# A change to a kernel

A Trainium2 kernel in Tile for eight cores. Each change is traced through the code before it is run; then its result is given, and at the end why.

## The inputs

From the reference program:

~~~python
D_MODEL = 1024
BATCH = 1
SEQ = 512
DEPTH = 1
CHUNK = 128
MLP_GROUPS = 8
MLP_GROUP_DIM = 128
MLP_WIDTH = MLP_GROUPS * MLP_GROUP_DIM
WINDOW = 128
N_Q_HEADS = 16
N_KV_HEADS = 2
HEAD_DIM = 64
Q_PER_KV = N_Q_HEADS // N_KV_HEADS
ATTN_WIDTH = N_Q_HEADS * HEAD_DIM
KV_WIDTH = N_KV_HEADS * HEAD_DIM
N_BRANCHES = 2
SPLITS = (2 * MLP_WIDTH,
          2 * MLP_WIDTH + ATTN_WIDTH,
          2 * MLP_WIDTH + ATTN_WIDTH + KV_WIDTH,
          2 * MLP_WIDTH + ATTN_WIDTH + 2 * KV_WIDTH)
IN_COLS = 2 * MLP_WIDTH + ATTN_WIDTH + 2 * KV_WIDTH + N_BRANCHES * D_MODEL
PEER_HEADS = 8
PEER_NKEYS = 128
PEER_EXPERTS = PEER_NKEYS * PEER_NKEYS
PEER_TOPK = 16
PEER_QDIM = 256
PEER_HALF = PEER_QDIM // 2
PEER_BLOCK = 128
ALPHA = (2.0 * DEPTH) ** 0.25
BETA = (8.0 * DEPTH) ** -0.25
LN_EPS = 1e-5
N_MOD = 6
kernel_name = 'hybrid_gmlp_swa_peer_block'
_drawn_inputs = setup_float32
def setup_float32(seed: int = 0) -> dict:
    key = jax.random.key(0)
    ks = jax.random.split(key, 24)
    nrm = lambda k, shape, s: jax.random.normal(k, shape, jnp.float32) * s
    L, D = DEPTH, D_MODEL
    return {
        'x': nrm(ks[0], (BATCH, SEQ, D), 1.0),
        'c': nrm(ks[1], (BATCH, D), 1.0),
        'w_ada': nrm(ks[2], (L, D, N_MOD * D), 0.1 * D ** -0.5),
        'b_ada': nrm(ks[3], (L, N_MOD * D), 0.02),
        'w_in': nrm(ks[4], (L, D, IN_COLS), D ** -0.5),
        'lnv_g': 1.0 + nrm(ks[5], (L, MLP_WIDTH), 0.02),
        'lnv_b': nrm(ks[6], (L, MLP_WIDTH), 0.02),
        'w_spatial': nrm(ks[7], (L, MLP_GROUPS, CHUNK, CHUNK), CHUNK ** -0.5),
        'b_spatial': 1.0 + nrm(ks[8], (L, MLP_GROUPS, CHUNK), 0.1),
        'attn_sinks': nrm(ks[9], (L, N_Q_HEADS), 0.5),
        'w_proj_a': nrm(ks[10], (L, MLP_WIDTH, D), BETA * MLP_WIDTH ** -0.5),
        'w_proj_b': nrm(ks[11], (L, ATTN_WIDTH, D), BETA * ATTN_WIDTH ** -0.5),
        'w_out': nrm(ks[12], (L, D, D), BETA * D ** -0.5),
        'ln1_g': 1.0 + nrm(ks[13], (L, D), 0.02),
        'ln1_b': nrm(ks[14], (L, D), 0.02),
        'w_pq': nrm(ks[15], (L, D, PEER_HEADS * PEER_QDIM), D ** -0.5),
        'sub_keys1': nrm(ks[16], (L, PEER_HEADS, PEER_NKEYS, PEER_HALF), PEER_HALF ** -0.5),
        'sub_keys2': nrm(ks[17], (L, PEER_HEADS, PEER_NKEYS, PEER_HALF), PEER_HALF ** -0.5),
        'peer_u': nrm(ks[18], (L, PEER_EXPERTS, D), D ** -0.5),
        'peer_v': nrm(ks[19], (L, PEER_EXPERTS, D), BETA * PEER_HEADS ** -0.5),
        'ln2_g': 1.0 + nrm(ks[20], (L, D), 0.02),
        'ln2_b': nrm(ks[21], (L, D), 0.02),
    }
def setup_float32(seed=0):
    import zlib
    import numpy as np
    out = dict(_drawn_inputs(seed))
    spreads = {}
    factors = {'b_ada': 3.206,
     'lnv_g': 33.676,
     'lnv_b': 32.658,
     'b_spatial': 4.131,
     'attn_sinks': 152.515,
     'ln2_g': 25.683,
     'ln2_b': 23.953,
     'w_proj_b': 3.41}
    for name, (base, spread) in spreads.items():
        noise = np.random.default_rng([zlib.crc32(name.encode()), seed]).standard_normal(out[name].shape)
        drawn = base * np.exp(spread * noise) if base else spread * noise
        out[name] = __import__('jax').numpy.asarray(drawn.astype(out[name].dtype))
    for name, factor in factors.items():
        out[name] = (out[name] * factor).astype(out[name].dtype)
    return out
def setup_inputs():
    return {k: jnp.asarray(v).astype(jnp.bfloat16) for k, v in setup_float32(0).items()}
~~~

## The kernel

This version passes the check below. Parts that the changes do not touch are left out, as marked.

~~~python
from concourse import mybir
import concourse.bass as bass
BF = mybir.dt.bfloat16
F32 = mybir.dt.float32
I32 = mybir.dt.int32
ALU = mybir.AluOpType
ACT = mybir.ActivationFunctionType
AX = mybir.AxisListType
ET = mybir.EngineType
ALPHA = 2.0 ** 0.25
EPS = 1e-5
CORES = ("core_a", "core_b", "hbm")
GROUPS = [list(range(8))]
def input_shard_spec():
    return {
        "peer_u": (None, CORES, None),
        "peer_v": (None, CORES, None),
        "w_pq": (None, None, CORES),
        "w_proj_a": (None, None, CORES),
        "w_proj_b": (None, None, CORES),
        "w_out": (None, CORES, None),
        "sub_keys1": (None, CORES, None, None),
# ... lines 23 to 29 left out
def kernel(tc, ins, outs):
    with tc.tile_pool(name="keep", bufs=1) as keep, \
            tc.tile_pool(name="ps", bufs=8, space=bass.MemoryType.PSUM) as psp, \
            tc.manual_schedule(engines={ET.PE, ET.DVE, ET.Activation, ET.Pool, ET.SP}):
        _body(tc, ins, outs[0], keep, psp)
def _body(tc, ins, out, keep, psp):
    nc = tc.nc
    V, A, P, T, S = nc.vector, nc.scalar, nc.gpsimd, nc.tensor, nc.sync
    pid = nc.sync.partition_id()
    def kt(shape, dt, name):
        return keep.tile(shape, dt, name=name)
    work_cm = tc.tile_pool(name="work", bufs=2)
    work = work_cm.__enter__()
    p1_cm = tc.tile_pool(name="p1", bufs=1)
    p1 = p1_cm.__enter__()
    def kp(shape, dt, name, tag=None):
        return p1.tile(shape, dt, name=name, tag=tag or name)
    def wt(shape, dt, name, bufs=2):
        return work.tile(shape, dt, name=name, bufs=bufs)
    def bank(name="b"):
        return psp.tile([128, 512], F32, name=name, tag="b")
    def bankb(name="b"):
        return psp.tile([128, 1024], BF, name=name, tag="b")
    bulk = []
    def ld(dst, src, depth=3, after=None):
        i = S.dma_start(out=dst, in_=src)
        deps = [after] if after is not None else []
        if len(bulk) >= depth:
            deps.append(bulk[-depth])
        for x in deps:
            tc.add_manual_dep(i.ins, x.ins.name,
                              mybir.DependencyInfo(mybir.DependencyClass.Sync, mybir.DependencyReason.DATA),
                              reason="few loads in flight")
        bulk.append(i)
    h2e = kt([128, 8, 512], BF, "h2e")
    mod1e = kt([128, 8, 2], F32, "mod1e")
    mod2e = kt([128, 8, 4], F32, "mod2e")
    vste = kt([128, 8, 8], F32, "vste")
    aR = kt([128, 8, 512], BF, "aR")
    oR = [kt([128, 8, 128], BF, f"oR{n}") for n in range(4)]
    Mr = [kt([128, 1024], BF, f"Mr{n}") for n in range(4)]
    Lr = [kt([16, 3, 8, 16], BF, f"Lr{q}") for q in range(4)]
    Gd = [kt([128, 8, 256], BF, f"Gd{q}") for q in range(4)]
    Pr = [kt([128, 1024], BF, f"Pr{q}") for q in range(3)]
    Pr3 = [kt([128, 512], BF, f"Pr3{h}") for h in range(2)]
    Yr = [kt([128, 1024], BF, f"Yr{q}") for q in range(4)]
# ... lines 76 to 78 left out
    S.dma_start(out=crow[:], in_=ins["c"][0].rearrange("(k p) -> k p", p=128))
    ada1 = kp([128, 8, 256], BF, "ada1", "t4")
    S.dma_start(out=ada1[:], in_=w_ada[:, :, bass.ds(pid * 256, 256)])
    brow1 = kp([1, 256], BF, "brow1")
    S.dma_start(out=brow1[:], in_=ins["b_ada"][:, bass.ds(pid * 256, 256)])
# ... lines 84 to 86 left out
        S.dma_start(out=xn[:, n, :], in_=xr[:, n, :])
# ... lines 88 to 90 left out
    wg = [win[:, :, 576:704], win[:, :, 704:832]]
    hot = kp([128, 512], BF, "hot")
    V.memset(hot[:], 0.0)
    ident = kt([128, 128], BF, "ident")
    P.memset(ident[:], 1.0)
    P.affine_select(out=ident[:], in_=ident[:], pattern=[[-1, 128]], compare_op=ALU.is_equal, fill=0.0, base=0,
                    channel_multiplier=1)
    one = kt([1, 128], BF, "one")
    P.memset(one[:], 1.0)
    gate = kp([1, 8], BF, "gate")
    cc_cm = tc.collective(replica_groups=GROUPS, sems=30, shared_outs=[
        t[:] for t in [h2e, mod1e, mod2e, vste, aR] + oR + Mr + Lr + Gd + Pr + Pr3 + Yr])
    cc = cc_cm.__enter__()
    sems = iter(cc.sems)
    ngate = [0]
    def xchg(dst, src, gated=False, **kw):
        sem = next(sems)
        cc.remote_dma_broadcast_einops(dst, src, remote_sem=sem, **kw)
        cc.wait_inc(sem, 16, acquire=[dst])
        if gated:
            ngate[0] += 1
            return P.memset(gate[0:1, ngate[0]:ngate[0] + 1], 0.0)
    def warm(n):
        b = bank()
        for _ in range(n):
            T.matmul(b[:], lhsT=hot[:, 0:128], rhs=hot[:], start=True, stop=True)
    dmy = kp([1, 8], F32, "dmy")
# ... lines 118 to 122 left out
    V.scalar_tensor_tensor(out=cs2[:], in0=th[:], scalar=1.0, in1=crow[:], op0=ALU.add, op1=ALU.mult)
    csr = wt([8, 128], BF, "csr")
    V.tensor_scalar(out=csr[:], in0=cs2[:], scalar1=0.5, scalar2=None, op0=ALU.mult)
# ... lines 126 to 128 left out
    V.tensor_copy(out=cs[:], in_=b[:, 0:8])
    warm(1)
    def modcols(ada, brow, n, dst):
        b = bank()
        for j in range(n):
            for k in range(8):
                T.matmul(b[:, j:j + 1], lhsT=ada[:, k, j * 128:(j + 1) * 128], rhs=cs[:, k:k + 1],
                         start=(k == 0), stop=False)
            T.matmul(b[:, j:j + 1], lhsT=brow[0:1, j * 128:(j + 1) * 128], rhs=one[0:1, 0:1], start=False, stop=True)
        V.tensor_copy(out=dst, in_=b[:, 0:n])
# ... lines 139 to 147 left out
    S.dma_start(out=snk[:], in_=ins["attn_sinks"][0:1, :].to_broadcast([128, 2]))
    wsn = kp([128, 128], BF, "wsn")
    S.dma_start(out=wsn[:], in_=ins["w_spatial"][0, 0])
    bsr = kp([1, 128], BF, "bsr")
    S.dma_start(out=bsr[:], in_=ins["b_spatial"][0])
    lvg = kp([128, 1], BF, "lvg")
    S.dma_start(out=lvg[:], in_=ins["lnv_g"][0].unsqueeze(1), allow_slow_non_contiguous=True)
    lvb = kp([128, 128], BF, "lvb")
    S.dma_start(out=lvb[:], in_=ins["lnv_b"][0:1, :].to_broadcast([128, 128]))
    ld(wva, w_in[:, :, bass.ds(kvo + 3200, 64)])
    qz = [kp([128, 512], BF, "qz0"), kp([128, 512], BF, "qz1")]
    P.memset(qz[0][64:128, :], 0.0)
    P.memset(qz[1][0:64, :], 0.0)
    maskb = kt([128, 256], BF, "maskb")
    P.memset(maskb[:], 0.0)
    P.affine_select(out=maskb[:], in_=maskb[:], pattern=[[-1, 256]], compare_op=ALU.is_ge, fill=-1e30, base=128,
                    channel_multiplier=1)
    P.affine_select(out=maskb[:], in_=maskb[:], pattern=[[1, 256]], compare_op=ALU.is_ge, fill=-1e30, base=-1,
                    channel_multiplier=-1)
    mhalf = kt([128, 8], F32, "mhalf")
    P.memset(mhalf[:], -0.5)
    iot = kt([128, 128, 16], BF, "iot")
    ioi = kt([128, 256], I32, "ioi")
    sel = kt([128, 16], BF, "sel")
    selq = kt([128, 4, 64], BF, "selq")
    with nc.allow_low_precision("0/1 values"):
        V.tensor_reduce(out=sel[:], in_=ident[:].rearrange("p (r q) -> p q r", r=8), axis=AX.X, op=ALU.add)
    V.memset(selq[:], 0.0)
    for n in range(4):
        V.tensor_copy(out=selq[:, n, n * 16:(n + 1) * 16], in_=sel[:])
# ... lines 178 to 186 left out
    V.tensor_scalar(out=sc1p[:].rearrange("p (r j) -> p r j", j=2), in0=mod1e[:, 4:8, :], scalar1=1.0,
                    scalar2=None, op0=ALU.add)
    warm(6)
    for k in (0, 6, 1, 2, 4, 3, 5, 7):
        src = tb[k // 2][:, (k % 2) * 512:(k % 2 + 1) * 512]
# ... lines 192 to 197 left out
    P.affine_select(out=wsm[:], in_=wsn[:], pattern=[[-1, 128]], compare_op=ALU.is_ge, fill=0.0, base=0,
                    channel_multiplier=1)
# ... lines 200 to 207 left out
        V.bn_stats(out=bs6[:], in_=vg[:, n])
        V.bn_aggr(out=vst[:, n], in_=bs6[:])
    gv = xchg(vste[:], vst[:].rearrange("p n s -> p (n s)"), True, repeat="R p f -> S p R f")
    ld(wg[0], w_in[:, :, bass.ds(pid * 128 + 3328, 128)], 3, gv)
    ld(wg[1], w_in[:, :, bass.ds(pid * 128 + 4352, 128)])
    brow2 = kp([1, 512], BF, "brow2")
    S.dma_start(out=brow2[:], in_=ins["b_ada"][:, bass.ds(pid * 512 + 2048, 512)])
    ada2 = kp([128, 8, 512], BF, "ada2", "t8")
    ld(ada2[:, 0:4], w_ada[:, 0:4, bass.ds(pid * 512 + 2048, 512)])
    ld(ada2[:, 4:8], w_ada[:, 4:8, bass.ds(pid * 512 + 2048, 512)])
    l1t = kp([16, 128], BF, "l1t")
    wpa = kp([128, 8, 128], BF, "wpa")
    wpb = kp([128, 8, 128], BF, "wpb")
    wor = kp([128, 1024], BF, "wor")
    xo = kp([64, 1024], BF, "xo")
    wpq = kp([128, 8, 256], BF, "wpq", "t4")
    skn = kp([128, 2, 128], BF, "skn")
    pu = ins["peer_u"][0].rearrange("(i p) d -> p i d", p=128)
    uTs = kt([128, 16, 1024], BF, "uTs")
    def ldu(lo, hi, after=None):
        for i in range(lo, hi):
            ld(uTs[:, i], pu[:, i, :], 2, after if i == lo else None)
    def ldrest(after):
        S.dma_start(out=l1t[0:8, :], in_=ins["ln1_g"][0].rearrange("(k p) -> k p", p=128))
        S.dma_start(out=l1t[8:16, :], in_=ins["ln1_b"][0].rearrange("(k p) -> k p", p=128))
# ... lines 233 to 239 left out
        S.dma_start(out=skn[:, 0], in_=ins["sub_keys1"][0, 0])
        S.dma_start(out=skn[:, 1], in_=ins["sub_keys2"][0, 0])
        ldu(0, 4)
    P.iota(iot[:], [[1, 128], [0, 16]], base=0, channel_multiplier=0, allow_small_or_imprecise_dtypes=True)
    P.iota(ioi[:], [[0, 2], [1, 128]], base=0, channel_multiplier=0)
    def projT(w):
        b = bank()
        for k in range(8):
            T.matmul(b[:], lhsT=w[:, k, :], rhs=hT[:, k, :], start=(k == 0), stop=(k == 7))
        return b
# ... lines 250 to 252 left out
    A.copy(out=wsT[:], in_=b[:, 0:128])
# ... lines 254 to 257 left out
    V.tensor_copy(out=wk[:, :, 64:128], in_=wk[:, :, 0:64])
# ... lines 259 to 262 left out
    A.copy(out=xb[:], in_=xp[:, 0:128])
# ... lines 264 to 266 left out
    V.tensor_tensor(out=sq[:], in0=vv4[:, :, :, 0], in1=vv4[:, :, :, 0], op=ALU.mult)
    mean = wt([128, 4], F32, "mean")
    V.tensor_reduce(out=mean[:], in_=vv4[:, :, :, 0].rearrange("p r n -> p n r"), axis=AX.X, op=ALU.add)
    V.tensor_tensor(out=sq[:], in0=sq[:], in1=vv4[:, :, :, 1], op=ALU.add)
    V.tensor_scalar(out=mean[:], in0=mean[:], scalar1=0.125, scalar2=None, op0=ALU.mult)
    ex2 = wt([128, 4], F32, "ex2")
    V.tensor_reduce(out=ex2[:], in_=sq[:].rearrange("p r n -> p n r"), axis=AX.X, op=ALU.add)
    msq = wt([128, 4], F32, "msq")
    V.tensor_tensor(out=msq[:], in0=mean[:], in1=mean[:], op=ALU.mult)
    var = wt([128, 4], F32, "var")
    V.scalar_tensor_tensor(out=var[:], in0=ex2[:], scalar=0.125, in1=msq[:], op0=ALU.mult, op1=ALU.subtract)
    V.tensor_scalar(out=var[:], in0=var[:], scalar1=EPS, scalar2=EPS, op0=ALU.add, op1=ALU.max)
    rst = wt([128, 4], F32, "rst")
    P.tensor_tensor(out=rst[:], in0=var[:], in1=mhalf[:, 0:4], op=ALU.pow)
    nsnk = kp([128, 2], F32, "nsnk")
    V.tensor_scalar(out=nsnk[:], in0=snk[:], scalar1=-1.0, scalar2=None, op0=ALU.mult)
    lvgf = kp([128, 1], F32, "lvgf")
    V.tensor_copy(out=lvgf[:], in_=lvg[:])
    V.tensor_scalar(out=qz[0][0:64, :], in0=b[0:64, :], scalar1=0.125, scalar2=None, op0=ALU.mult)
    A.activation(qz[1][64:128, :], b[64:128, :], ACT.Copy, scale=0.125)
    kT = kp([128, 512], BF, "kT")
    b = projT(wk)
    A.copy(out=kT[:], in_=b[:])
    vn = kp([128, 4, 128], BF, "vn")
    mx = bank()
    for n in range(4):
        V.tensor_scalar(out=vn[:, n], in0=vg[:, n], scalar1=mean[:, n:n + 1], scalar2=rst[:, n:n + 1],
                        op0=ALU.subtract, op1=ALU.mult)
        T.matmul(mx[:, n * 128:(n + 1) * 128], lhsT=vn[:, n], rhs=wsT[:], start=True, stop=True)
    am = wt([128, 512], BF, "am", 1)
    V.scalar_tensor_tensor(out=am[:].rearrange("p (n t) -> p n t", n=4), in0=mx[:].rearrange("p (n t) -> p n t", n=4),
                           scalar=lvgf[:, 0:1], in1=xb[:].unsqueeze(1).broadcast_to([128, 4, 128]), op0=ALU.mult,
                           op1=ALU.add)
    aT = kp([128, 512], BF, "aT")
    V.tensor_tensor(out=aT[:], in0=am[:], in1=uT[:], op=ALU.mult)
# ... lines 302 to 320 left out
    def softmax(n):
        nk = 2 - kbs[n]
        mxs = wt([128, 2], F32, "mxs")
        V.tensor_reduce(out=mxs[:], in_=scs[n], axis=AX.X, op=ALU.max)
        V.scalar_tensor_tensor(out=nm[:, n], in0=mxs[:], scalar=-1.0, in1=nsnk[:], op0=ALU.mult, op1=ALU.min)
        for h in range(2):
            A.activation(prs[n][:, h, 0:nk * 128], scs[n][:, h], ACT.Exp, bias=nm[:, n, h:h + 1],
                         accum_out=sm[:, n, h:h + 1])
        if n % 2:
            g = slice(n - 1, n + 1)
            sd = wt([128, 2, 2], F32, "sd")
            V.tensor_tensor(out=sd[:], in0=nm[:, g], in1=snk[:].unsqueeze(1).broadcast_to([128, 2, 2]), op=ALU.add)
            A.activation(es[:, g], sd[:], ACT.Exp)
    def scaled(g):
        V.tensor_tensor(out=sm[:, g], in0=sm[:, g], in1=es[:, g], op=ALU.add)
        V.reciprocal(out=rs[:, g], in_=sm[:, g])
        for n in range(g.start, g.stop):
            nk = 2 - kbs[n]
            for h in range(2):
                V.tensor_scalar(out=prs[n][:, h, 0:nk * 128], in0=prs[n][:, h, 0:nk * 128], scalar1=rs[:, n, h:h + 1],
                                scalar2=None, op0=ALU.mult)
    os = kp([128, 512], BF, "os")
    pTs = {}
    def ptrans(n):
        nk = 2 - kbs[n]
        b = bankb()
        for h in range(2):
            for y in range(nk):
                T.transpose(b[:, (h * nk + y) * 128:(h * nk + y + 1) * 128], prs[n][:, h, y * 128:(y + 1) * 128],
                            ident[:])
        pTs[n] = wt([128, 512], BF, "pT", 4)
        if n % 2:
            V.tensor_copy(out=pTs[n][:, 0:nk * 256], in_=b[:, 0:nk * 256])
        else:
            A.copy(out=pTs[n][:, 0:nk * 256], in_=b[:, 0:nk * 256])
    def pv(n):
        nk = 2 - kbs[n]
        oT = bank("oT")
        for h in range(2):
            for y in range(nk):
                T.matmul(oT[h * 64:(h + 1) * 64, 0:128], lhsT=va[:, n - 1 + kbs[n] + y, :],
                         rhs=pTs[n][:, (h * nk + y) * 128:(h * nk + y + 1) * 128], start=(y == 0), stop=(y == nk - 1))
        A.copy(out=os[:, n * 128:(n + 1) * 128], in_=oT[:, 0:128])
        return xchg(oR[n][:], os[:, n * 128:(n + 1) * 128], n == 3, repeat="R p f -> S p R f")
    for n in range(4):
        softmax(n)
    gs = kp([128, 2, 512], BF, "gs")
    gbs = [projT(wg[0])]
    va = kp([128, 4, 64], BF, "va")
    b = bank()
    for n in range(4):
        for k in range(8):
            T.matmul(b[:, n * 64:(n + 1) * 64], lhsT=hT[:, k, n * 128:(n + 1) * 128], rhs=wva[:, k, :],
                     start=(k == 0), stop=(k == 7))
    A.copy(out=va[:].rearrange("p n f -> p (n f)"), in_=b[:, 0:256])
    gbs.append(projT(wg[1]))
    scaled(slice(0, 2))
    ptrans(0)
    ptrans(1)
    scaled(slice(2, 4))
    m2 = kp([128, 4], F32, "m2")
    modcols(ada2, brow2, 4, m2[:])
    xchg(mod2e[:], m2[:], repeat="R p f -> S p R f")
# ... lines 384 to 388 left out
    g2 = pv(3)
    ldu(4, 8, g2)
    A.activation(dmy[0:1, 2:3], hot[0:1, 0:1], ACT.Gelu)
    for j in range(2):
        tg = wt([128, 512], BF, "tg", bufs=2)
        A.activation(tg[:], gbs[j][:], ACT.Tanh, scale=0.5)
        V.tensor_scalar(out=gs[:, j], in0=tg[:], scalar1=0.5, scalar2=0.5, op0=ALU.mult, op1=ALU.add)
    skT = kp([128, 2, 128], BF, "skT")
    b = bankb()
    for s in range(2):
        T.transpose(b[:, s * 128:(s + 1) * 128], skn[:, s], ident[:])
    A.copy(out=skT[:].rearrange("p s f -> p (s f)"), in_=b[:, 0:256])
    pqT = kp([128, 2, 1024], BF, "pqT")
    for s in range(2):
# ... lines 403 to 409 left out
    w12 = kt([128, 8, 256], BF, "w12")
    def w12part(k2):
        b = bank()
        for k in range(2):
            for s in range(2):
                T.matmul(b[:, k * 256 + s * 128:k * 256 + (s + 1) * 128],
                         lhsT=pqT[:, s, (k2 * 2 + k) * 128:(k2 * 2 + k + 1) * 128], rhs=skT[:, s], start=True, stop=True)
        A.copy(out=w12[:, k2 * 2:k2 * 2 + 2].rearrange("p k n -> p (k n)"), in_=b[:])
    def uprep(i, eng):
        b = bankb()
        for k in range(8):
            T.transpose(b[:, k * 128:(k + 1) * 128], uTs[:, i, k * 128:(k + 1) * 128], ident[:])
        if eng is V:
            V.tensor_copy(out=uTs[:, i], in_=b[:])
        else:
            A.copy(out=uTs[:, i], in_=b[:])
    m2f = mod2e[:].rearrange("p r j -> p (r j)")
    g12 = kp([128, 16], BF, "g12")
    for j, off in ((0, 0), (1, 24)):
        V.tensor_scalar(out=g12[:, j * 8:j * 8 + 8], in0=m2f[:, off:off + 8], scalar1=1.0, scalar2=1.0 / ALPHA,
                        op0=ALU.add, op1=ALU.mult)
    grow = kt([128, 2, 1024], BF, "grow")
    def growrow(j):
        for hf in range(2):
            b = bank()
            for k in range(4):
                kk = j * 8 + hf * 4 + k
                T.matmul(b[:, k * 128:(k + 1) * 128], lhsT=g12[:, kk:kk + 1].to_broadcast([128, 128]), rhs=ident[:],
                         start=True, stop=True)
            A.copy(out=grow[:, j, hf * 512:(hf + 1) * 512], in_=b[:])
    growrow(0)
    V.tensor_tensor(out=wor[:], in0=wor[:], in1=grow[:, 0], op=ALU.mult)
    b = bankb()
    T.transpose(b[:, 0:16], l1t[:], ident[0:16, 0:16])
    l1c = kp([128, 2, 8], F32, "l1c")
    V.tensor_copy(out=l1c[:].rearrange("p a k -> p (a k)"), in_=b[:, 0:16])
    hA = kt([128, 8], F32, "hA")
    V.scalar_tensor_tensor(out=hA[:], in0=m2f[:, 16:24], scalar=1.0, in1=l1c[:, 0], op0=ALU.add, op1=ALU.mult)
    hB = kt([128, 8], F32, "hB")
    V.scalar_tensor_tensor(out=hB[:], in0=m2f[:, 16:24], scalar=1.0, in1=l1c[:, 1], op0=ALU.add, op1=ALU.mult)
    V.tensor_tensor(out=hB[:], in0=hB[:], in1=m2f[:, 8:16], op=ALU.add)
    uprep(0, V)
    uprep(1, A)
    mA = bank("mA")
    for r in range(8):
        T.matmul(mA[:], lhsT=wpa[:, r, :], rhs=aR[:, r, :], start=(r == 0), stop=(r == 7))
    tA = kp([128, 512], BF, "tA")
    V.tensor_tensor(out=tA[:], in0=mA[:], in1=gs[:, 0], op=ALU.mult)
    mg = kp([128, 512], BF, "mg")
    def mergeb(n):
        c = slice(n * 128, (n + 1) * 128)
        mB = bank("mB")
        for r in range(8):
            T.matmul(mB[:, 0:128], lhsT=wpb[:, r, :], rhs=oR[n][:, r, :], start=(r == 0), stop=(r == 7))
        tB = wt([128, 128], BF, "tB")
        V.tensor_tensor(out=tB[:], in0=mB[:, 0:128], in1=gs[:, 1, c], op=ALU.mult)
        V.tensor_tensor(out=mg[:, c], in0=tA[:, c], in1=tB[:], op=ALU.add)
    def mix(n):
        c = slice(n * 128, (n + 1) * 128)
        pm = wt([128, 1024], BF, "pm")
        for hf in range(2):
            b = bank()
            T.matmul(b[:], lhsT=mg[:, c], rhs=wor[:, hf * 512:(hf + 1) * 512], start=True, stop=True)
            if hf and n % 2:
                V.tensor_copy(out=pm[:, 512:1024], in_=b[:])
            else:
                A.copy(out=pm[:, hf * 512:(hf + 1) * 512], in_=b[:])
        return xchg(Mr[n][:], pm[:], n == 3, rearrange="R (S p) f -> S (R p) f")
    mergeb(0)
    mergeb(1)
    mix(0)
    mergeb(2)
    mix(1)
    mergeb(3)
    mix(2)
    g3 = mix(3)
    ldu(8, 14, g3)
    l1r = kt([64, 2, 1024], BF, "l1r")
    S.dma_start(out=l1r[:, 0], in_=ins["ln1_g"][0:1, :].to_broadcast([64, 1024]))
    S.dma_start(out=l1r[:, 1], in_=ins["ln1_b"][0:1, :].to_broadcast([64, 1024]))
    yb = [bank("yb0"), bank("yb1")]
    st = wt([64, 2, 6], F32, "st")
    for hf in range(2):
        c = slice(hf * 512, (hf + 1) * 512)
        T.matmul(yb[hf][0:64, :], lhsT=ident[0:64, 0:64], rhs=xo[:, c], start=True, stop=False)
    def mixsum(n, hfs=(0, 1)):
        for hf in hfs:
            T.matmul(yb[hf][0:64, :], lhsT=selq[:, n], rhs=Mr[n][:, hf * 512:(hf + 1) * 512], start=False,
                     stop=(n == 3))
    w12part(0)
    w12part(1)
    uprep(2, V)
    mixsum(0)
    w12part(2)
    uprep(3, V)
    mixsum(1)
    w12part(3)
    mixsum(2)
    uprep(4, V)
    mixsum(3)
    for hf in range(2):
        V.bn_stats(out=st[:, hf], in_=yb[hf][0:64, :])
    mv = wt([64, 2], F32, "mv")
    V.bn_aggr(out=mv[:], in_=st[:].rearrange("p a b -> p (a b)"))
    ve = wt([64, 1], F32, "ve")
    V.tensor_scalar(out=ve[:], in0=mv[:, 1:2], scalar1=EPS / ALPHA ** 2, scalar2=None, op0=ALU.add)
    r1 = wt([64, 1], F32, "r1")
    P.tensor_tensor(out=r1[:], in0=ve[:], in1=mhalf[0:64, 0:1], op=ALU.pow)
    nb = wt([64, 1], F32, "nb")
    V.scalar_tensor_tensor(out=nb[:], in0=mv[:, 0:1], scalar=-1.0, in1=r1[:], op0=ALU.mult, op1=ALU.mult)
    z = kt([64, 1024], BF, "z")
    A.activation(z[:, 0:512], yb[0][0:64, :], ACT.Identity, bias=nb[:, 0:1], scale=r1[:, 0:1])
    V.tensor_scalar(out=z[:, 512:1024], in0=yb[1][0:64, :], scalar1=mv[:, 0:1], scalar2=r1[:, 0:1], op0=ALU.subtract,
                    op1=ALU.mult)
    uprep(5, A)
    h2 = kp([128, 8, 64], BF, "h2")
    hbk = [bankb(), bankb()]
    for k in range(8):
        e, o = (0, k) if k < 3 else (1, k - 3)
        T.transpose(hbk[e][:, o * 64:(o + 1) * 64], z[:, k * 128:(k + 1) * 128], ident[0:64, 0:64])
        if e:
            V.tensor_scalar(out=h2[:, k], in0=hbk[e][:, o * 64:(o + 1) * 64], scalar1=hA[:, k:k + 1],
                            scalar2=hB[:, k:k + 1], op0=ALU.mult, op1=ALU.add)
        else:
            A.activation(h2[:, k], hbk[e][:, o * 64:(o + 1) * 64], ACT.Identity, bias=hB[:, k:k + 1],
                         scale=hA[:, k:k + 1])
    g4 = xchg(h2e[:], h2[:].rearrange("p k t -> p (k t)"), True, repeat="R p f -> S p R f")
    ldu(14, 16, g4)
    for i in range(6, 11):
        uprep(i, A if i % 3 == 1 else V)
    growrow(1)
    p1_cm.__exit__(None, None, None)
    work_cm.__exit__(None, None, None)
    p2_cm = tc.tile_pool(name="p2", bufs=1, reuse_waits="tile")
    p2 = p2_cm.__enter__()
    def w2(shape, dt, name, bufs=2, tag=None):
        return p2.tile(shape, dt, name=name, bufs=bufs, tag=tag or name)
    pv_ = ins["peer_v"][0].rearrange("(i p) d -> p i d", p=128)
    vv = []
    for i in range(16):
        v = p2.tile([128, 1024], BF, name=f"vv{i}")
        ld(v[:], pv_[:, i], 4)
        vv.append(v)
    H = p2.tile([128, 16, 512], BF, name="H")
    l2r = p2.tile([48, 2, 1024], BF, name="l2r")
    S.dma_start(out=l2r[:, 0], in_=ins["ln2_g"][0:1, :].to_broadcast([48, 1024]))
    S.dma_start(out=l2r[:, 1], in_=ins["ln2_b"][0:1, :].to_broadcast([48, 1024]))
    h2v = h2e[:].rearrange("p r (k q t) -> p r k q t", k=8, q=4)
    h2k = h2e[:].rearrange("p r (k t) -> p r k t", k=8)
    hqs, sbank = {}, {}
    def hqcopy(q):
        hq = w2([128, 8, 8, 16], BF, "hq", 2, "t2")
        V.tensor_copy(out=hq[:], in_=h2v[:, :, :, q, :].rearrange("p r k t -> p k r t"))
        hqs[q] = hq
    def scores(q):
        b = bank()
        for k in range(8):
            T.matmul(b[:, 0:256], lhsT=hqs[q][:, k].rearrange("p r t -> p (r t)"), rhs=w12[:, k], start=(k == 0),
                     stop=(k == 7))
        sbank[q] = b
    def route(q):
        sk = w2([128, 256], I32, "sk", 1)
        V.scalar_tensor_tensor(out=sk[:], in0=sbank[q][:, 0:256].bitcast(I32), scalar=-128, in1=ioi[:],
                               op0=ALU.bitwise_and, op1=ALU.bitwise_or)
# ... lines 574 to 586 left out
        code = w2([128, 100], I32, "code", 1)
        V.tensor_scalar(out=ix[:, 0], in0=tvi[:, 0], scalar1=127, scalar2=7, op0=ALU.bitwise_and,
                        op1=ALU.logical_shift_left)
        V.tensor_scalar(out=ix[:, 1], in0=tvi[:, 1], scalar1=127, scalar2=None, op0=ALU.bitwise_and)
# ... lines 591 to 601 left out
        V.scalar_tensor_tensor(out=cm[:], in0=cd[:].bitcast(I32), scalar=-16384, in1=code[:], op0=ALU.bitwise_and,
                               op1=ALU.bitwise_or)
        cmf = cm[:].bitcast(F32)
        tp = w2([128, 16], F32, "tp")
        V.max(out=tp[:, 0:8], in_=cmf)
        mr2 = w2([128, 100], F32, "mr2", 1)
        V.match_replace(out=mr2[:], in_to_replace=tp[:, 0:8], in_values=cmf, imm_value=-3e38)
# ... lines 609 to 613 left out
        L = w2([128, 48], BF, "L")
# ... lines 615 to 632 left out
    def lists(q):
        bt = bankb()
        for a in range(3):
            T.transpose(bt[:, a * 16:(a + 1) * 16], Lr[q][:, a].rearrange("p r k -> p (r k)"), ident[0:16, 0:16])
        LT = w2([128, 3, 16], BF, "LT")
        V.tensor_copy(out=LT[:].rearrange("p a t -> p (a t)"), in_=bt[:, 0:48])
        oa = w2([128, 128, 16], BF, "oa", 1)
        ob = w2([128, 128, 16], BF, "ob", 1)
        def row(a):
            return LT[:, a].unsqueeze(1).broadcast_to([128, 128, 16])
        V.tensor_tensor(out=oa[:], in0=iot[:], in1=row(1), op=ALU.is_equal)
        V.tensor_tensor(out=oa[:], in0=oa[:], in1=row(0), op=ALU.mult)
        V.tensor_tensor(out=ob[:], in0=iot[:], in1=row(2), op=ALU.is_equal)
        ohs[q] = (oa, ob)
    def gates(q):
        oa, ob = ohs[q]
        Gs = w2([128, 8, 16, 16], BF, "Gs", 1)
        for t4 in range(4):
            b = bank()
            for t in range(t4 * 4, t4 * 4 + 4):
                T.matmul(b[:, (t % 4) * 128:(t % 4 + 1) * 128], lhsT=ob[:, :, t], rhs=oa[:, :, t], start=True, stop=True)
            A.copy(out=Gs[:].rearrange("p s i t -> p (s i) t")[:, :, t4 * 4:t4 * 4 + 4],
                   in_=b[:].rearrange("p (t c) -> p c t", t=4))
        xchg(Gd[q][:], Gs[:].rearrange("p s i t -> p s (i t)"), rearrange="R p S f -> S p R f")
    def hidden(i):
        b = bank()
        for k in range(8):
            T.matmul(b[:].rearrange("p (r t) -> p r t", r=8), lhsT=uTs[:, i, k * 128:(k + 1) * 128], rhs=h2k[:, :, k, :],
                     start=(k == 0), stop=(k == 7))
        A.activation(H[:, i], b[:], ACT.Gelu)
    def up(i):
        uprep(i, A)
# ... lines 665 to 667 left out
    scores(1)
    route(0)
    hidden(0)
    hidden(1)
    x1 = z
    V.tensor_tensor(out=x1[:], in0=z[:], in1=l1r[:, 0], op=ALU.mult)
    V.tensor_tensor(out=x1[:], in0=x1[:], in1=l1r[:, 1], op=ALU.add)
    hqcopy(2)
    hqcopy(3)
    scores(2)
    scores(3)
    route(1)
    hidden(2)
    hidden(3)
    lists(0)
    hidden(4)
    up(11)
    route(2)
    hidden(5)
    up(12)
    hidden(6)
    up(13)
    gates(0)
    hidden(7)
    up(14)
    lists(1)
    hidden(8)
    up(15)
    route(3)
    hidden(9)
    hidden(10)
    gates(1)
    lists(2)
    hidden(11)
    hidden(12)
    lists(3)
    hidden(13)
    gates(2)
    hidden(14)
    hidden(15)
    Hv = H[:].rearrange("p i (r q t) -> p i r q t", r=8, q=4)
    outv = out[0].rearrange("(q r p) d -> q r p d", r=8, q=4)
    def gated(q):
        PT = w2([128, 16, 128], BF, "PT")
        gv = Gd[q][:].rearrange("p r (i t) -> p i r t", i=16)
        for i4 in range(4):
            V.tensor_tensor(out=PT[:, i4 * 4:i4 * 4 + 4].rearrange("p i (r t) -> p i r t", r=8),
                            in0=Hv[:, i4 * 4:i4 * 4 + 4, :, q, :], in1=gv[:, i4 * 4:i4 * 4 + 4], op=ALU.mult)
        return PT
    def experts(q, PT, mid=None):
        bs = [bank(), bank()]
        pp = w2([128, 1024], BF, "pp", 2, "t2")
        def evac(hf):
            V.tensor_tensor(out=pp[:, hf * 512:(hf + 1) * 512], in0=bs[hf][:], in1=grow[:, 1, hf * 512:(hf + 1) * 512],
                            op=ALU.mult)
        for hf in range(2):
            for i in range(16):
                T.matmul(bs[hf][:], lhsT=PT[:, i], rhs=vv[i][:, hf * 512:(hf + 1) * 512], start=(i == 0),
                         stop=(i == 15))
                if mid is not None and hf == 0 and i == 12:
                    mid()
            evac(hf)
            if q == 3:
                xchg(Pr3[hf][:], pp[:, hf * 512:(hf + 1) * 512], rearrange="R (S p) f -> S (R p) f")
        if q < 3:
            xchg(Pr[q][:], pp[:], rearrange="R (S p) f -> S (R p) f")
    def norm2(q0, nq):
        m = nq * 16
        st2 = w2([48, 2, 6], F32, "st2")
        yb = []
        for hf in range(2):
            c = slice(hf * 512, (hf + 1) * 512)
            b = bank()
            T.matmul(b[0:m, :], lhsT=ident[0:64, q0 * 16:q0 * 16 + m], rhs=x1[:, c], start=True, stop=False)
            for n in range(nq):
                src = Pr3[hf][:] if q0 == 3 else Pr[q0 + n][:, c]
                T.matmul(b[0:m, :], lhsT=selq[:, n, 0:m], rhs=src, start=False, stop=(n == nq - 1))
            V.bn_stats(out=st2[0:m, hf], in_=b[0:m, :])
            yb.append(b)
        mv2 = w2([48, 2], F32, "mv2")
        V.bn_aggr(out=mv2[0:m], in_=st2[0:m].rearrange("p a b -> p (a b)"))
# ... lines 749 to 777 left out
~~~

## The check

Each version is built for the chip and then run in the instruction-level simulator with its race detector on. The run must end, and the outputs must be finite and agree with the reference within bounds. A version can fail by a data race, a semaphore race, a deadlock, NaN or inf, wrong values, a read of memory that it has not written, or a refusal by the build. The simulator fills memory that was never written with NaN and refuses most reads of bytes that still belong to an earlier tile. Tile gives a tile its slot at its first write; tiles of one tag take their slots in the order in which the code first writes them, while other ready work may be reordered; a deadlock over slots is found when the kernel is built.

## Change 1, to the kernel above

~~~diff
--- before.py
+++ after.py
@@ -61,7 +61,7 @@
                               mybir.DependencyInfo(mybir.DependencyClass.Sync, mybir.DependencyReason.DATA),
                               reason="few loads in flight")
         bulk.append(i)
-    h2e = kt([128, 8, 512], BF, "h2e")
+    h2x = [kt([128, 8, 256], BF, f"h2x{h}") for h in range(2)]
     mod1e = kt([128, 8, 2], F32, "mod1e")
     mod2e = kt([128, 8, 4], F32, "mod2e")
     vste = kt([128, 8, 8], F32, "vste")
@@ -98,8 +98,8 @@
     one = kt([1, 128], BF, "one")
     P.memset(one[:], 1.0)
     gate = kp([1, 8], BF, "gate")
-    cc_cm = tc.collective(replica_groups=GROUPS, sems=30, shared_outs=[
-        t[:] for t in [h2e, mod1e, mod2e, vste, aR] + oR + Mr + Lr + Gd + Pr + Pr3 + Yr])
+    cc_cm = tc.collective(replica_groups=GROUPS, sems=31, shared_outs=[
+        t[:] for t in h2x + [mod1e, mod2e, vste, aR] + oR + Mr + Lr + Gd + Pr + Pr3 + Yr])
     cc = cc_cm.__enter__()
     sems = iter(cc.sems)
     ngate = [0]
@@ -155,6 +155,8 @@
     lvb = kp([128, 128], BF, "lvb")
     S.dma_start(out=lvb[:], in_=ins["lnv_b"][0:1, :].to_broadcast([128, 128]))
     ld(wva, w_in[:, :, bass.ds(kvo + 3200, 64)])
+    xo = kp([128, 1024], BF, "xo")
+    z = kt([128, 1024], BF, "z")
     qz = [kp([128, 512], BF, "qz0"), kp([128, 512], BF, "qz1")]
     P.memset(qz[0][64:128, :], 0.0)
     P.memset(qz[1][0:64, :], 0.0)
@@ -164,6 +166,8 @@
                     channel_multiplier=1)
     P.affine_select(out=maskb[:], in_=maskb[:], pattern=[[1, 256]], compare_op=ALU.is_ge, fill=-1e30, base=-1,
                     channel_multiplier=-1)
+    P.memset(xo[64:128, :], 0.0)
+    P.memset(z[64:128, :], 0.0)
     mhalf = kt([128, 8], F32, "mhalf")
     P.memset(mhalf[:], -0.5)
     iot = kt([128, 128, 16], BF, "iot")
@@ -219,7 +223,6 @@
     wpa = kp([128, 8, 128], BF, "wpa")
     wpb = kp([128, 8, 128], BF, "wpb")
     wor = kp([128, 1024], BF, "wor")
-    xo = kp([64, 1024], BF, "xo")
     wpq = kp([128, 8, 256], BF, "wpq", "t4")
     skn = kp([128, 2, 128], BF, "skn")
     pu = ins["peer_u"][0].rearrange("(i p) d -> p i d", p=128)
@@ -365,7 +368,6 @@
     for n in range(4):
         softmax(n)
     gs = kp([128, 2, 512], BF, "gs")
-    gbs = [projT(wg[0])]
     va = kp([128, 4, 64], BF, "va")
     b = bank()
     for n in range(4):
@@ -373,14 +375,13 @@
             T.matmul(b[:, n * 64:(n + 1) * 64], lhsT=hT[:, k, n * 128:(n + 1) * 128], rhs=wva[:, k, :],
                      start=(k == 0), stop=(k == 7))
     A.copy(out=va[:].rearrange("p n f -> p (n f)"), in_=b[:, 0:256])
-    gbs.append(projT(wg[1]))
     scaled(slice(0, 2))
+    m2 = kp([128, 4], F32, "m2")
+    modcols(ada2, brow2, 4, m2[:])
+    xchg(mod2e[:], m2[:], repeat="R p f -> S p R f")
     ptrans(0)
     ptrans(1)
     scaled(slice(2, 4))
-    m2 = kp([128, 4], F32, "m2")
-    modcols(ada2, brow2, 4, m2[:])
-    xchg(mod2e[:], m2[:], repeat="R p f -> S p R f")
     pv(0)
     pv(1)
     ptrans(2)
@@ -388,33 +389,6 @@
     pv(2)
     g2 = pv(3)
     ldu(4, 8, g2)
-    A.activation(dmy[0:1, 2:3], hot[0:1, 0:1], ACT.Gelu)
-    for j in range(2):
-        tg = wt([128, 512], BF, "tg", bufs=2)
-        A.activation(tg[:], gbs[j][:], ACT.Tanh, scale=0.5)
-        V.tensor_scalar(out=gs[:, j], in0=tg[:], scalar1=0.5, scalar2=0.5, op0=ALU.mult, op1=ALU.add)
-    skT = kp([128, 2, 128], BF, "skT")
-    b = bankb()
-    for s in range(2):
-        T.transpose(b[:, s * 128:(s + 1) * 128], skn[:, s], ident[:])
-    A.copy(out=skT[:].rearrange("p s f -> p (s f)"), in_=b[:, 0:256])
-    pqT = kp([128, 2, 1024], BF, "pqT")
-    for s in range(2):
-        b = bankb()
-        for k in range(8):
-            T.transpose(b[:, k * 128:(k + 1) * 128], wpq[:, k, s * 128:(s + 1) * 128], ident[:])
-        if s:
-            A.copy(out=pqT[:, s], in_=b[:])
-        else:
-            V.tensor_copy(out=pqT[:, s], in_=b[:])
-    w12 = kt([128, 8, 256], BF, "w12")
-    def w12part(k2):
-        b = bank()
-        for k in range(2):
-            for s in range(2):
-                T.matmul(b[:, k * 256 + s * 128:k * 256 + (s + 1) * 128],
-                         lhsT=pqT[:, s, (k2 * 2 + k) * 128:(k2 * 2 + k + 1) * 128], rhs=skT[:, s], start=True, stop=True)
-        A.copy(out=w12[:, k2 * 2:k2 * 2 + 2].rearrange("p k n -> p (k n)"), in_=b[:])
     def uprep(i, eng):
         b = bankb()
         for k in range(8):
@@ -437,25 +411,21 @@
                 T.matmul(b[:, k * 128:(k + 1) * 128], lhsT=g12[:, kk:kk + 1].to_broadcast([128, 128]), rhs=ident[:],
                          start=True, stop=True)
             A.copy(out=grow[:, j, hf * 512:(hf + 1) * 512], in_=b[:])
-    growrow(0)
-    V.tensor_tensor(out=wor[:], in0=wor[:], in1=grow[:, 0], op=ALU.mult)
-    b = bankb()
-    T.transpose(b[:, 0:16], l1t[:], ident[0:16, 0:16])
-    l1c = kp([128, 2, 8], F32, "l1c")
-    V.tensor_copy(out=l1c[:].rearrange("p a k -> p (a k)"), in_=b[:, 0:16])
-    hA = kt([128, 8], F32, "hA")
-    V.scalar_tensor_tensor(out=hA[:], in0=m2f[:, 16:24], scalar=1.0, in1=l1c[:, 0], op0=ALU.add, op1=ALU.mult)
-    hB = kt([128, 8], F32, "hB")
-    V.scalar_tensor_tensor(out=hB[:], in0=m2f[:, 16:24], scalar=1.0, in1=l1c[:, 1], op0=ALU.add, op1=ALU.mult)
-    V.tensor_tensor(out=hB[:], in0=hB[:], in1=m2f[:, 8:16], op=ALU.add)
-    uprep(0, V)
-    uprep(1, A)
     mA = bank("mA")
     for r in range(8):
         T.matmul(mA[:], lhsT=wpa[:, r, :], rhs=aR[:, r, :], start=(r == 0), stop=(r == 7))
-    tA = kp([128, 512], BF, "tA")
+    def gatecols(j):
+        b = projT(wg[j])
+        tg = wt([128, 512], BF, "tg", bufs=2)
+        A.activation(tg[:], b[:], ACT.Tanh, scale=0.5)
+        V.tensor_scalar(out=gs[:, j], in0=tg[:], scalar1=0.5, scalar2=0.5, op0=ALU.mult, op1=ALU.add)
+    gatecols(0)
+    tA = kp([128, 512], BF, "tA", "vn")
     V.tensor_tensor(out=tA[:], in0=mA[:], in1=gs[:, 0], op=ALU.mult)
-    mg = kp([128, 512], BF, "mg")
+    growrow(0)
+    V.tensor_tensor(out=wor[:], in0=wor[:], in1=grow[:, 0], op=ALU.mult)
+    gatecols(1)
+    mg = kp([128, 512], BF, "mg", "kT")
     def mergeb(n):
         c = slice(n * 128, (n + 1) * 128)
         mB = bank("mB")
@@ -466,11 +436,11 @@
         V.tensor_tensor(out=mg[:, c], in0=tA[:, c], in1=tB[:], op=ALU.add)
     def mix(n):
         c = slice(n * 128, (n + 1) * 128)
-        pm = wt([128, 1024], BF, "pm")
+        pm = wt([128, 1024], BF, "pm", 4)
         for hf in range(2):
             b = bank()
             T.matmul(b[:], lhsT=mg[:, c], rhs=wor[:, hf * 512:(hf + 1) * 512], start=True, stop=True)
-            if hf and n % 2:
+            if hf and n != 2:
                 V.tensor_copy(out=pm[:, 512:1024], in_=b[:])
             else:
                 A.copy(out=pm[:, hf * 512:(hf + 1) * 512], in_=b[:])
@@ -478,66 +448,105 @@
     mergeb(0)
     mergeb(1)
     mix(0)
+    mix(1)
     mergeb(2)
-    mix(1)
     mergeb(3)
     mix(2)
     g3 = mix(3)
-    ldu(8, 14, g3)
+    ldu(8, 11, g3)
+    A.activation(dmy[0:1, 2:3], hot[0:1, 0:1], ACT.Gelu)
+    b = bankb()
+    T.transpose(b[:, 0:16], l1t[:], ident[0:16, 0:16])
+    l1c = kp([128, 2, 8], F32, "l1c")
+    V.tensor_copy(out=l1c[:].rearrange("p a k -> p (a k)"), in_=b[:, 0:16])
+    hA = kt([128, 8], F32, "hA")
+    V.scalar_tensor_tensor(out=hA[:], in0=m2f[:, 16:24], scalar=1.0, in1=l1c[:, 0], op0=ALU.add, op1=ALU.mult)
+    hB = kt([128, 8], F32, "hB")
+    V.scalar_tensor_tensor(out=hB[:], in0=m2f[:, 16:24], scalar=1.0, in1=l1c[:, 1], op0=ALU.add, op1=ALU.mult)
+    V.tensor_tensor(out=hB[:], in0=hB[:], in1=m2f[:, 8:16], op=ALU.add)
+    skT = kp([128, 2, 128], BF, "skT")
+    b = bankb()
+    for s in range(2):
+        T.transpose(b[:, s * 128:(s + 1) * 128], skn[:, s], ident[:])
+    A.copy(out=skT[:].rearrange("p s f -> p (s f)"), in_=b[:, 0:256])
+    pqT = kp([128, 2, 1024], BF, "pqT")
+    for s in range(2):
+        b = bankb()
+        for k in range(8):
+            T.transpose(b[:, k * 128:(k + 1) * 128], wpq[:, k, s * 128:(s + 1) * 128], ident[:])
+        if s:
+            A.copy(out=pqT[:, s], in_=b[:])
+        else:
+            V.tensor_copy(out=pqT[:, s], in_=b[:])
+    w12 = kt([128, 8, 256], BF, "w12")
+    def w12part(k2):
+        b = bank()
+        for k in range(2):
+            for s in range(2):
+                T.matmul(b[:, k * 256 + s * 128:k * 256 + (s + 1) * 128],
+                         lhsT=pqT[:, s, (k2 * 2 + k) * 128:(k2 * 2 + k + 1) * 128], rhs=skT[:, s], start=True, stop=True)
+        A.copy(out=w12[:, k2 * 2:k2 * 2 + 2].rearrange("p k n -> p (k n)"), in_=b[:])
+    h2 = kt([128, 2, 8, 32], BF, "h2")
+    ybs = {}
+    def mixsum(hf):
+        yb = [bank(f"yb{c}") for c in range(2)]
+        for c in range(2):
+            T.matmul(yb[c][0:64, :], lhsT=ident[:, 0:64], rhs=xo[:, c * 512:(c + 1) * 512], start=True, stop=False)
+        for n in (2 * hf, 2 * hf + 1):
+            for c in range(2):
+                T.matmul(yb[c][0:64, :], lhsT=selq[:, n], rhs=Mr[n][:, c * 512:(c + 1) * 512], start=False,
+                         stop=(n % 2 == 1))
+        ybs[hf] = yb
+    def norm1(hf):
+        yb = ybs[hf]
+        h = slice(hf * 32, hf * 32 + 32)
+        st = wt([64, 2, 6], F32, "st")
+        for c in range(2):
+            V.bn_stats(out=st[h, c], in_=yb[c][h, :])
+        mv = wt([64, 2], F32, "mv")
+        V.bn_aggr(out=mv[h], in_=st[h].rearrange("p a b -> p (a b)"))
+        ve = wt([64, 1], F32, "ve")
+        V.tensor_scalar(out=ve[h], in0=mv[h, 1:2], scalar1=EPS / ALPHA ** 2, scalar2=None, op0=ALU.add)
+        r1 = wt([64, 1], F32, "r1")
+        P.tensor_tensor(out=r1[h], in0=ve[h], in1=mhalf[h, 0:1], op=ALU.pow)
+        nb = wt([64, 1], F32, "nb")
+        V.scalar_tensor_tensor(out=nb[h], in0=mv[h, 0:1], scalar=-1.0, in1=r1[h], op0=ALU.mult, op1=ALU.mult)
+        A.activation(z[h, 0:512], yb[0][h, :], ACT.Identity, bias=nb[h, 0:1], scale=r1[h, 0:1])
+        V.tensor_scalar(out=z[h, 512:1024], in0=yb[1][h, :], scalar1=mv[h, 0:1], scalar2=r1[h, 0:1],
+                        op0=ALU.subtract, op1=ALU.mult)
+    def expert_in(hf):
+        h = slice(hf * 32, hf * 32 + 32)
+        hbk = [bankb(), bankb()]
+        for k in range(8):
+            e, o = (0, k) if k < 3 else (1, k - 3)
+            T.transpose(hbk[e][:, o * 32:(o + 1) * 32], z[h, k * 128:(k + 1) * 128], ident[h, h])
+        for k in range(8):
+            e, o = (0, k) if k < 3 else (1, k - 3)
+            src = hbk[e][:, o * 32:(o + 1) * 32]
+            if e:
+                V.tensor_scalar(out=h2[:, hf, k], in0=src, scalar1=hA[:, k:k + 1], scalar2=hB[:, k:k + 1],
+                                op0=ALU.mult, op1=ALU.add)
+            else:
+                A.activation(h2[:, hf, k], src, ACT.Identity, bias=hB[:, k:k + 1], scale=hA[:, k:k + 1])
+        return xchg(h2x[hf][:], h2[:, hf].rearrange("p k t -> p (k t)"), hf == 0, repeat="R p f -> S p R f")
+    mixsum(0)
+    w12part(0)
+    w12part(1)
+    norm1(0)
+    uprep(0, A)
+    mixsum(1)
+    g4 = expert_in(0)
+    ldu(11, 16, g4)
     l1r = kt([64, 2, 1024], BF, "l1r")
     S.dma_start(out=l1r[:, 0], in_=ins["ln1_g"][0:1, :].to_broadcast([64, 1024]))
     S.dma_start(out=l1r[:, 1], in_=ins["ln1_b"][0:1, :].to_broadcast([64, 1024]))
-    yb = [bank("yb0"), bank("yb1")]
-    st = wt([64, 2, 6], F32, "st")
-    for hf in range(2):
-        c = slice(hf * 512, (hf + 1) * 512)
-        T.matmul(yb[hf][0:64, :], lhsT=ident[0:64, 0:64], rhs=xo[:, c], start=True, stop=False)
-    def mixsum(n, hfs=(0, 1)):
-        for hf in hfs:
-            T.matmul(yb[hf][0:64, :], lhsT=selq[:, n], rhs=Mr[n][:, hf * 512:(hf + 1) * 512], start=False,
-                     stop=(n == 3))
-    w12part(0)
-    w12part(1)
+    w12part(2)
+    w12part(3)
+    norm1(1)
+    uprep(1, A)
     uprep(2, V)
-    mixsum(0)
-    w12part(2)
-    uprep(3, V)
-    mixsum(1)
-    w12part(3)
-    mixsum(2)
+    uprep(3, A)
     uprep(4, V)
-    mixsum(3)
-    for hf in range(2):
-        V.bn_stats(out=st[:, hf], in_=yb[hf][0:64, :])
-    mv = wt([64, 2], F32, "mv")
-    V.bn_aggr(out=mv[:], in_=st[:].rearrange("p a b -> p (a b)"))
-    ve = wt([64, 1], F32, "ve")
-    V.tensor_scalar(out=ve[:], in0=mv[:, 1:2], scalar1=EPS / ALPHA ** 2, scalar2=None, op0=ALU.add)
-    r1 = wt([64, 1], F32, "r1")
-    P.tensor_tensor(out=r1[:], in0=ve[:], in1=mhalf[0:64, 0:1], op=ALU.pow)
-    nb = wt([64, 1], F32, "nb")
-    V.scalar_tensor_tensor(out=nb[:], in0=mv[:, 0:1], scalar=-1.0, in1=r1[:], op0=ALU.mult, op1=ALU.mult)
-    z = kt([64, 1024], BF, "z")
-    A.activation(z[:, 0:512], yb[0][0:64, :], ACT.Identity, bias=nb[:, 0:1], scale=r1[:, 0:1])
-    V.tensor_scalar(out=z[:, 512:1024], in0=yb[1][0:64, :], scalar1=mv[:, 0:1], scalar2=r1[:, 0:1], op0=ALU.subtract,
-                    op1=ALU.mult)
-    uprep(5, A)
-    h2 = kp([128, 8, 64], BF, "h2")
-    hbk = [bankb(), bankb()]
-    for k in range(8):
-        e, o = (0, k) if k < 3 else (1, k - 3)
-        T.transpose(hbk[e][:, o * 64:(o + 1) * 64], z[:, k * 128:(k + 1) * 128], ident[0:64, 0:64])
-        if e:
-            V.tensor_scalar(out=h2[:, k], in0=hbk[e][:, o * 64:(o + 1) * 64], scalar1=hA[:, k:k + 1],
-                            scalar2=hB[:, k:k + 1], op0=ALU.mult, op1=ALU.add)
-        else:
-            A.activation(h2[:, k], hbk[e][:, o * 64:(o + 1) * 64], ACT.Identity, bias=hB[:, k:k + 1],
-                         scale=hA[:, k:k + 1])
-    g4 = xchg(h2e[:], h2[:].rearrange("p k t -> p (k t)"), True, repeat="R p f -> S p R f")
-    ldu(14, 16, g4)
-    for i in range(6, 11):
-        uprep(i, A if i % 3 == 1 else V)
-    growrow(1)
     p1_cm.__exit__(None, None, None)
     work_cm.__exit__(None, None, None)
     p2_cm = tc.tile_pool(name="p2", bufs=1, reuse_waits="tile")
@@ -550,16 +559,16 @@
         v = p2.tile([128, 1024], BF, name=f"vv{i}")
         ld(v[:], pv_[:, i], 4)
         vv.append(v)
-    H = p2.tile([128, 16, 512], BF, name="H")
+    H = p2.tile([128, 2, 16, 256], BF, name="H")
     l2r = p2.tile([48, 2, 1024], BF, name="l2r")
     S.dma_start(out=l2r[:, 0], in_=ins["ln2_g"][0:1, :].to_broadcast([48, 1024]))
     S.dma_start(out=l2r[:, 1], in_=ins["ln2_b"][0:1, :].to_broadcast([48, 1024]))
-    h2v = h2e[:].rearrange("p r (k q t) -> p r k q t", k=8, q=4)
-    h2k = h2e[:].rearrange("p r (k t) -> p r k t", k=8)
+    h2v = [h[:].rearrange("p r (k q t) -> p r k q t", k=8, q=2) for h in h2x]
+    h2k = [h[:].rearrange("p r (k t) -> p r k t", k=8) for h in h2x]
     hqs, sbank = {}, {}
     def hqcopy(q):
         hq = w2([128, 8, 8, 16], BF, "hq", 2, "t2")
-        V.tensor_copy(out=hq[:], in_=h2v[:, :, :, q, :].rearrange("p r k t -> p k r t"))
+        V.tensor_copy(out=hq[:], in_=h2v[q // 2][:, :, :, q % 2, :].rearrange("p r k t -> p k r t"))
         hqs[q] = hq
     def scores(q):
         b = bank()
@@ -654,65 +663,69 @@
             A.copy(out=Gs[:].rearrange("p s i t -> p (s i) t")[:, :, t4 * 4:t4 * 4 + 4],
                    in_=b[:].rearrange("p (t c) -> p c t", t=4))
         xchg(Gd[q][:], Gs[:].rearrange("p s i t -> p s (i t)"), rearrange="R p S f -> S p R f")
-    def hidden(i):
+    def hidden(i2, hf):
         b = bank()
-        for k in range(8):
-            T.matmul(b[:].rearrange("p (r t) -> p r t", r=8), lhsT=uTs[:, i, k * 128:(k + 1) * 128], rhs=h2k[:, :, k, :],
-                     start=(k == 0), stop=(k == 7))
-        A.activation(H[:, i], b[:], ACT.Gelu)
-    def up(i):
-        uprep(i, A)
+        for i in (2 * i2, 2 * i2 + 1):
+            for k in range(8):
+                T.matmul(b[:, (i % 2) * 256:(i % 2 + 1) * 256].rearrange("p (r t) -> p r t", r=8),
+                         lhsT=uTs[:, i, k * 128:(k + 1) * 128], rhs=h2k[hf][:, :, k, :], start=(k == 0), stop=(k == 7))
+        A.activation(H[:, hf, 2 * i2:2 * i2 + 2].rearrange("p i t -> p (i t)"), b[:], ACT.Gelu)
+    def up(*ii):
+        for i in ii:
+            uprep(i, A)
     hqcopy(0)
     hqcopy(1)
     scores(0)
+    expert_in(1)
     scores(1)
+    hidden(0, 0)
+    hidden(1, 0)
     route(0)
-    hidden(0)
-    hidden(1)
-    x1 = z
-    V.tensor_tensor(out=x1[:], in0=z[:], in1=l1r[:, 0], op=ALU.mult)
-    V.tensor_tensor(out=x1[:], in0=x1[:], in1=l1r[:, 1], op=ALU.add)
     hqcopy(2)
     hqcopy(3)
+    up(5)
+    hidden(2, 0)
+    up(6, 7)
     scores(2)
     scores(3)
+    hidden(3, 0)
     route(1)
-    hidden(2)
-    hidden(3)
     lists(0)
-    hidden(4)
-    up(11)
+    up(8, 9)
+    hidden(4, 0)
+    up(10, 11)
+    hidden(5, 0)
     route(2)
-    hidden(5)
-    up(12)
-    hidden(6)
-    up(13)
+    x1 = z
+    V.tensor_tensor(out=x1[0:64], in0=z[0:64], in1=l1r[:, 0], op=ALU.mult)
+    V.tensor_tensor(out=x1[0:64], in0=x1[0:64], in1=l1r[:, 1], op=ALU.add)
+    up(12, 13)
+    hidden(6, 0)
     gates(0)
-    hidden(7)
-    up(14)
     lists(1)
-    hidden(8)
-    up(15)
+    up(14, 15)
+    hidden(7, 0)
     route(3)
-    hidden(9)
-    hidden(10)
+    hidden(0, 1)
+    hidden(1, 1)
     gates(1)
     lists(2)
-    hidden(11)
-    hidden(12)
+    hidden(2, 1)
+    hidden(3, 1)
+    hidden(4, 1)
+    gates(2)
     lists(3)
-    hidden(13)
-    gates(2)
-    hidden(14)
-    hidden(15)
-    Hv = H[:].rearrange("p i (r q t) -> p i r q t", r=8, q=4)
+    hidden(5, 1)
+    hidden(6, 1)
+    hidden(7, 1)
+    Hv = H[:].rearrange("p h i (r q t) -> p h i r q t", r=8, q=2)
     outv = out[0].rearrange("(q r p) d -> q r p d", r=8, q=4)
     def gated(q):
         PT = w2([128, 16, 128], BF, "PT")
         gv = Gd[q][:].rearrange("p r (i t) -> p i r t", i=16)
         for i4 in range(4):
             V.tensor_tensor(out=PT[:, i4 * 4:i4 * 4 + 4].rearrange("p i (r t) -> p i r t", r=8),
-                            in0=Hv[:, i4 * 4:i4 * 4 + 4, :, q, :], in1=gv[:, i4 * 4:i4 * 4 + 4], op=ALU.mult)
+                            in0=Hv[:, q // 2, i4 * 4:i4 * 4 + 4, :, q % 2, :], in1=gv[:, i4 * 4:i4 * 4 + 4], op=ALU.mult)
         return PT
     def experts(q, PT, mid=None):
         bs = [bank(), bank()]
@@ -738,7 +751,7 @@
         for hf in range(2):
             c = slice(hf * 512, (hf + 1) * 512)
             b = bank()
-            T.matmul(b[0:m, :], lhsT=ident[0:64, q0 * 16:q0 * 16 + m], rhs=x1[:, c], start=True, stop=False)
+            T.matmul(b[0:m, :], lhsT=ident[:, q0 * 16:q0 * 16 + m], rhs=x1[:, c], start=True, stop=False)
             for n in range(nq):
                 src = Pr3[hf][:] if q0 == 3 else Pr[q0 + n][:, c]
                 T.matmul(b[0:m, :], lhsT=selq[:, n, 0:m], rhs=src, start=False, stop=(n == nq - 1))
~~~

### Trace

1. The diff, hunk by hunk.
 - `h2e` [128,8,512] becomes `h2x[0..1]`, each [128,8,256], in `keep`; `shared_outs` follows and `sems` goes from 30 to 31.
 - `xo` grows from 64 to 128 partitions and moves up, as does `z`; `P.memset` zeroes rows 64:128 of both.
 - The two early `projT(wg[j])` calls go; the `mod2e` exchange moves ahead of `ptrans(0)`.
 - The gate, `skT`, `pqT`, `w12`, `l1c`, `hA`, `hB` blocks move later; `gatecols` is new; `tA` takes tag "vn" and `mg` tag "kT".
 - `pm` has 4 buffers, and `mix(1)` is issued before `mergeb(2)`.
 - The first norm is split into `mixsum(hf)`, `norm1(hf)`, `expert_in(hf)`; `h2` becomes a `keep` tile [128,2,8,32].
 - The old tail before `p1_cm.__exit__` is deleted: `mixsum(3)`, the norm, `uprep(5, A)`, the transposes, the exchange, `ldu(14, 16, g4)`, the loop `uprep` 6..10, and `growrow(1)`.
 - `H` is [128,2,16,256]; `hidden(i2, hf)`, `up(*ii)` and the phase-2 order change; `norm2` contracts 128 rows of `x1`.

2. Semaphores. Do the exchanges still fit? One `xchg(h2e[:], ...)` becomes two, `expert_in(0)` and `expert_in(1)`. That is one more `next(sems)`, and `sems=31` supplies one more. `gate` has 8 columns; the gated count is unchanged, because only `hf == 0` gates. `expert_in(1)` runs after `p1_cm.__exit__` but does not write `gate`, which lives in `p1`. Closed by `hf == 0` as the gated argument.

3. What else does `expert_in(1)` touch after the pools close? `z`, `hA`, `hB`, `ident` and `h2` are all `kt`, and the banks are in `psp`. None is in `p1` or `work`. `norm1(1)`, which uses `wt`, is issued before the exits.

4. Partitions of `mixsum`. For hf=0 the opening matmul is `ident[:, 0:64]` [128,64] against `xo` [128,512] into `yb[c][0:64]`; then n=0 and n=1 with `selq[:, n]`, stop at n=1. Rows 0:32 are complete, and `norm1(0)` reads exactly h=0:32. For hf=1, n=2 and 3 fill rows 32:64, with stop at n=3; `norm1(1)` reads 32:64. `xo[64:128, :]` is zeroed, so the NaN fill of the added rows does not enter the product. The load of rows 0:64 sits in the left-out part of `ldrest`; its shape cannot be judged here.

5. `norm1` and `expert_in` operands. Every two-tensor instruction uses the same slice `h`, so start quadrants match. The transpose input is `z[h, 128 columns]` [32,128] with `ident[h, h]`, both at the same start partition, output [128,32]. Could row tiles 0 and 32 meet in one bank, which the Trainium skill's page "PSUM — Partial Sum Buffer" calls a collision? Each `expert_in` allocates its own `hbk` pair, and all eight transposes of one call share a row tile, so the two row tiles write different tiles. The evacuations go k<3 on ACT from `hbk[0]` and k>=3 on DVE from `hbk[1]`: one reading engine per bank.

6. PSUM slots, 8 in tag "b". Early peak: `yb` of half 0 (2), two `w12part` banks, one `uprep`, `yb` of half 1 (2), `hbk` (2). By the time the last are needed, `norm1(0)` and the `A.copy` evacuations, all issued earlier, have released theirs. In phase 2: `sbank[0]` 1, `hbk` 2, `sbank[1]` 1, two `hidden` banks = 6 before `route(0)` frees one. Nothing waits on a later reader.

7. SBUF tags. `tA` behind `vn`: the last printed reads of `vn` are the `mx` matmuls, long before. `mg` [128,512] BF in `kT`'s slot, 1024 bytes each: the score code is partly left out but precedes `softmax`. `hq` tag "t2", two slots: `hqcopy(2)` waits for `scores(0)`, already issued. Space: `pm` adds 4096 bytes, `tA` and `mg` give back 2048, and `h2` moves 1024 from `p1` to `keep`; the total cannot be formed with tiles left out.

8. Is every `uTs` slice transposed before use? Calls: `uprep` 0 to 4, then `up(5)`, `up(6, 7)`, `up(8, 9)`, `up(10, 11)`, `up(12, 13)`, `up(14, 15)`. `hidden(2, 0)` reads 4 and 5 after `up(5)`; `hidden(7, 0)` reads 14 and 15 after `up(14, 15)`. Loads: `ldu` 0–4, 4–8, 8–11, 11–16 cover all 16. In `hidden`, i even takes columns 0:256 and odd 256:512; each group finishes before the next opens, so the second `start` clearing the bank's bits harms nothing: the first sum is complete and its data is kept.

9. Gates. `gs[:, 0]` is written in `gatecols(0)` before `tA`; `gs[:, 1]` in `gatecols(1)` before `mergeb`. `wor` is scaled by `grow[:, 0]` after `growrow(0)`.

10. `grow` has two halves: who writes `grow[:, 1]`? The only writer is `A.copy(out=grow[:, j, hf * 512:(hf + 1) * 512], in_=b[:])` inside `growrow(j)`. Before, `growrow(0)` and `growrow(1)` were both called. The diff deletes `growrow(1)` just ahead of `p1_cm.__exit__`, and the added lines contain only `growrow(0)`. The phase-2 sequence from `hqcopy(0)` to `hidden(7, 1)` is printed whole in the diff and has no such call. The remaining left-out lines are untouched, and the earlier version already had its call at the deleted place.

11. Is that half read? `evac(hf)` in `experts` has `in1=grow[:, 1, hf * 512:(hf + 1) * 512]`, for every q and both halves. With q=0, hf=0 it reads columns 0:512 of half 1 on 128 partitions, 1024 bytes each, none written. `grow` is a `keep` tile with its own slot, first written by `growrow(0)` in half 0 only. The bytes hold the simulator's NaN fill.

12. Weighing. Semaphores, slots, partition slices and pool lifetimes hold on the printed lines. The unwritten `grow[:, 1]` is met on every schedule, at the first `evac`. The forecast is a read of never-written memory; NaN in the output is the nearest alternative label.

Verdict before the run: it reads memory that it has not written, or goes out of bounds (chance of passing: 4 in 100).

### Result

The version read memory that it had not written, or went out of bounds.

~~~text
concourse.bass_interp.WorkerFailure: Worker process crashed during simulation: 3 (exit code 1), 4 (exit code 1), 5 (exit code 1), 7 (exit code 1)
Worker 3 raised RuntimeError: Attempt to read data for sbuf tensor grow_689 (id: 123) accessed memory that's uninitialized
(The other workers' errors are in this exception's `raised`, and on stderr.)
~~~

## Trying a fix

Steps 10 and 11 found this fault. The message's `grow_689` is `grow`: its half 1, which `evac` reads, lost its only writer with the deleted `growrow(1)`. The call can return before `p1_cm.__exit__`, while `p1`, which holds the `g12` that `growrow` reads, is still open.

~~~diff
--- before.py
+++ after.py
@@ -548,4 +548,5 @@
     uprep(3, A)
     uprep(4, V)
+    growrow(1)
     p1_cm.__exit__(None, None, None)
     work_cm.__exit__(None, None, None)
~~~

`growrow(1)` writes all 1024 columns of half 1 before any `evac`, while `g12` is still live. It takes two more banks of tag "b", each freed by an `A.copy` that needs no later work, and no new SBUF. The recorded failure names only `grow`, and the cores that met it had got through much of the new order. What remains is the untested end: `evac`, the exchanges behind it and `norm2` over 128 rows, or a race hidden so far. Chance of passing: 85 in 100.

The patched version passed the check.

The pass confirms that the lost call was the fault and that nothing behind it fails the check; the patched version was not run on a chip. The patch cures: half 1 of `grow` is computed again. It restores one deleted line and keeps the rest of the change. By the code, any place after `growrow` is defined and before `p1` closes would write that half in time too. The forecast's "names only `grow`" holds for Worker 3; the errors of workers 4, 5 and 7 are not printed.

## Why change 1 failed

The deciding rule comes from the check: memory never written holds NaN, and a VectorE read of it such as `evac`'s ends the run. No timing matters. Before the change, the call `growrow(1)` after the `uprep` loop wrote the half that `evac` reads.

A chip would be harmed too, by the code alone: the expert sums in `bs[hf]` would be multiplied by whatever those bytes held, and the result in `pp` sent on through `Pr` and `Pr3`. What a chip would give is not run.

The trace in hindsight. The forecast was right, and steps 10 and 11 decided it. The semaphore count agrees with `shared_outs`, which lists 30 buffers before and 31 after, with `sems=31`; some of the `xchg` calls are left out, so the calls themselves cannot all be counted here.

Step 4 left the `xo` load in `ldrest` open, and step 7 rested on left-out score code for `kT` and formed no space total. The patched version passed with those lines unchanged, which settles these doubts for the check, not for a chip. No second fault showed.

To carry over. When a change rearranges a kernel by deleting one block and re-adding its pieces elsewhere, list every call in the deleted block and find each again in the added lines. For a helper called once per index, as `growrow(j)` is, match each index to the slice that a later instruction reads.
